# Gated recurrence plus neighbourhood attention, output projection and layer normalisation

A Trainium2 kernel in Tile, and a series of changes to it. Each change is traced through the code, then its result is given.

The kernel normalises the input, turns it with TensorE transposes, modulates it and splits it, like the weights, into high and low `F32R` parts, so that each projection accumulates three matmuls per 128-row block in PSUM. `hgrn` handles a bidirectional gated recurrence in groups of four 128-token blocks, using `diagonal` and `level` products inside a block and carried states between blocks. `Natten` handles neighbourhood attention in two halves: `scores` forms a softmax in `pbuf` tiles, `turned` transposes it and `sums` multiplies it by the values. Generators are interleaved so that projection matmuls run among the attention steps, and `out_fin` finishes with the residual and a layer norm. Tile orders the engines from recorded accesses, and each tag's `bufs` count limits how many of its tiles are live.

## The inputs

The reference program's inputs, by name, type and shape:

~~~text
x: float32 [1, 2048, 1024]
c: float32 [1, 1024]
ada_w: float32 [1, 1024, 3072]
ada_b: float32 [1, 3072]
w_in: float32 [1, 1024, 9216]
lb_logits: float32 [2, 1, 1024]
hg_norm_g: float32 [1, 128]
rpb: float32 [1, 16, 15, 31]
w_out: float32 [1, 2048, 1024]
ln_g: float32 [1, 1024]
ln_b: float32 [1, 1024]
~~~

## The kernel

This version passes the check below. Parts that the changes do not touch are left out, as marked.

~~~python
import math
from contextlib import ExitStack, contextmanager
from itertools import chain
import concourse.bass as bass
import concourse.tile as tile
from concourse import mybir
from concourse.masks import make_identity
from concourse._compat import with_exitstack
F32 = mybir.dt.float32
F32R = mybir.dt.float32r
U32 = mybir.dt.uint32
AF = mybir.ActivationFunctionType
ALU = mybir.AluOpType
PSUM = bass.MemoryType.PSUM
D = 1024
SEQ = 2048
P = 128
KT = D // P
HALF = 1024
GRP = 512
NHEAD = 8
NPAIR = 8
GW = 64
BIG = -1.0e30
ECAP = 1.0e18
ALPHA = 2.0 ** 0.25
LN_EPS = 1e-5
PRI = 1500
RMS_EPS = 1e-6
KS = (0, 8, 24, 32)
WR = 4
AHEAD = 10
@with_exitstack
def body(ctx: ExitStack, tc: tile.TileContext, t):
# ... lines 35 to 38 left out
    cp = ctx.enter_context(tc.tile_pool(name="cp", bufs=1))
    pp = ctx.enter_context(tc.tile_pool(name="pp", bufs=2, space=PSUM))
    main = ctx.enter_context(ExitStack())
    hp = main.enter_context(tc.tile_pool(name="hp", bufs=1))
    wp = main.enter_context(tc.tile_pool(name="wp", bufs=2))
    sh = main.enter_context(tc.tile_pool(name="sh", bufs=2))
    cur = {}
    @contextmanager
    def psum_phase(name, psb, pmap={}):
        with tc.tile_pool(name="p" + name, bufs=1, space=PSUM, reuse_waits="tile") as q:
            cur.update(psum=q, ps=psb, map=pmap)
            yield
    @contextmanager
    def phase(name, bufs, smap={}):
        with tc.tile_pool(name=name, bufs=1, reuse_waits="tile") as p:
            cur.update(pool=p, bufs=bufs, smap=smap)
            yield
    def dram(name, shape, dt=F32):
        if name in t:
            return t[name]
        return nc.dram_tensor(name, shape, dt, kind="Internal").ap()
# ... lines 60 to 75 left out
    def nm(s):
        cnt[0] += 1
        return f"{s}_{cnt[0]}"
    def tl(tag, dt=F32, shape=None):
        if tag in cur["smap"]:
            tag = cur["smap"][tag]
            return sh.tile([P, 512], dt, tag=tag, name=nm(tag), bufs=SH[tag])
        return cur["pool"].tile([P, 512] if shape is None else shape, dt, tag=tag, name=nm(tag), bufs=cur["bufs"].get(tag, 1))
    def short(dt=F32):
        return tl("s", dt)
    def ps(tag="mx"):
        if tag == "pj":
            return pp.tile([P, 512], F32, tag=tag, name=nm("pj"))
        tag = cur["map"].get(tag, tag)
        return cur["psum"].tile([P, 512], F32, tag=tag, name=nm("ps"), bufs=cur["ps"][tag])
    act.preload_act_table_set("natural_log_exp_and_others")
    ident = cp.tile([P, P], F32, name="ident")
    make_identity(nc, ident)
    ones = cp.tile([P, P], F32R, name="ones")
    pool.memset(ones.bitcast(F32), 1.0)
    eps_ln = cp.tile([P, 1], F32, name="eps_ln")
    pool.memset(eps_ln, LN_EPS)
    eps_rms = cp.tile([P, 1], F32, name="eps_rms")
    pool.memset(eps_rms, RMS_EPS)
    adab = cp.tile([P, 24], F32, name="adab")
    adab1 = cp.tile([P, KT], F32, name="adab1")
    shift = cp.tile([P, KT], F32, name="shift")
    scale1 = cp.tile([P, KT], F32, name="scale1")
    gatec = cp.tile([P, KT], F32, name="gatec")
    mod = {}
    def pinned(ins):
        return tc.keep_in_program_order(ins)
    def mod_silu():
        c8, r = (cp.tile([P, KT], F32, name=n) for n in ("c8", "c8r"))
# ... lines 110 to 122 left out
    def mod_load(k):
        mod["w", k] = tl("ada", shape=[P, 2 * D])
        dma(mod["w", k], t["ada_m"][k])
    def mod_sum(k):
        for s, (dst, bias) in enumerate(((shift, adab), (scale1, adab1))):
            w, c = mod["w", k][:, s * D:(s + 1) * D], slice(k, k + 1)
            dve.tensor_tensor_reduce(w, w, mod["c"], scale=1.0, scalar=bias[:, c], op0=ALU.mult, op1=ALU.add, accum_out=dst[:, c])
    gsum = cp.tile([P, KT], F32, name="gsum")
# ... lines 131 to 146 left out
    def rstd_of(dst, var):
        n = dst.shape[1]
        v = cp.tile([P, n], F32, tag=f"rs_v{n}", name=nm("v"), bufs=2)
        dve.tensor_scalar(v, var, 1.0, LN_EPS, op0=ALU.mult, op1=ALU.add)
        l = cp.tile([P, n], F32, tag=f"rs_l{n}", name=nm("l"), bufs=2)
# ... lines 152 to 166 left out
    def x_stat(mv, xs, i, pin=lambda x: x):
        st = cp.tile([P, 2, 6], F32, tag="bnst", name=nm("bnst"), bufs=4)
        for a in range(2):
            pin(dve.bn_stats(st[:, a, :], xs[i][a]))
        dve.bn_aggr(mv[:, i, :], st)
    def x_rates(mv):
        r = cp.tile([P, 4], F32, tag="xr", name=nm("xr"), bufs=2)
        rstd_of(r, mv[:, :, 1])
        b = cp.tile([P, 4], F32, tag="xb", name=nm("xb"), bufs=2)
        dve.scalar_tensor_tensor(b, mv[:, :, 0], -1.0, r, op0=ALU.mult, op1=ALU.mult)
        return mv, r, b
    def x_mv():
        return cp.tile([P, 4, 2], F32, tag="xmv", name=nm("xmv"), bufs=2)
    def x_stats(xs, pin=lambda x: x):
        mv = x_mv()
        for i in range(4):
            x_stat(mv, xs, i, pin)
        return x_rates(mv)
    def x_scale(xs, how, a, on_act=2, rows=range(4)):
        mv, r, b = how
        for i in rows:
            if i < on_act:
                act.activation(xs[i][a], xs[i][a], AF.Identity, scale=r[:, i:i + 1], bias=b[:, i:i + 1])
            else:
                dve.tensor_scalar(xs[i][a], xs[i][a], mv[:, i, 0:1], r[:, i:i + 1], op0=ALU.subtract, op1=ALU.mult)
    def h_turn(xs, k):
        pt = ps("pt")
        for i in range(4):
            pe.transpose(pt[:, i * P:(i + 1) * P], xs[i][k // 4][:, (k % 4) * P:(k % 4 + 1) * P], ident)
        return pt
    def h_high(pt, k, hi, early=False):
        tmp = short()
        act.activation(tmp, pt, AF.Identity, scale=scale1[:, k:k + 1], bias=shift[:, k:k + 1])
# ... lines 200 to 204 left out
    def h_piece(xs, k, hi, lo):
        tmp = h_high(h_turn(xs, k), k, hi)
        dve.tensor_tensor(lo, tmp, hi, op=ALU.subtract)
    hts = {}
    def h_alloc():
        for g in range(2):
            for k in range(KT):
                for s in range(2):
                    hts[g, k, s] = hp.tile([P, GRP], F32R, tag=f"h{g}_{k}_{s}", name=nm("h"))
    def load_split(src, nb, alloc=None, pri=PRI, raws=None):
        his, los = [], []
        with tc.high_priority(offset=pri):
            for i in range(nb):
                raw = raws() if raws else wp.tile([P, 512], F32, tag="wraw", name=nm("wr"), bufs=WR)
# ... lines 219 to 221 left out
                else:
                    hi = wp.tile([P, 512], F32R, tag="whi", name=nm("wh"), bufs=4)
                    lo = wp.tile([P, 512], F32R, tag="wlo", name=nm("wl"), bufs=4)
# ... lines 225 to 229 left out
    def proj_mm(pz, his, los, g, k):
        wh = his[k // 4][:, (k % 4) * P:(k % 4 + 1) * P]
        wl = los[k // 4][:, (k % 4) * P:(k % 4 + 1) * P]
        for n, (a, b) in enumerate(((wh, hts[g, k, 0]), (wh, hts[g, k, 1]), (wl, hts[g, k, 0]))):
            pe.matmul(pz, a, b, start=(k == 0 and n == 0), stop=(k == KT - 1 and n == 2))
    def vproj(src, dst, half, feed=None, fine=False):
        his, los = feed.take(4) if feed else load_split(lambda i: src[:, i * 512:(i + 1) * 512], 4)
        for t2 in range(2):
# ... lines 238 to 258 left out
    lbt = cp.tile([P, 16], F32, name="lbt")
    l1m = cp.tile([P, 16], F32, name="l1m")
    lg = cp.tile([P, 16], F32, name="lbl")
# ... lines 262 to 269 left out
    normg = cp.tile([P, 1], F32, name="normg")
    sfb, pdb, pd_i, msk = [], [], [0], {}
    def hgrn_init():
        p = cur["pool"]
        msk["mskd"] = p.tile([P, 3, 32], F32, tag="mskd", name="mskd")
        dma(msk["mskd"], t["mskd"])
        for i in range(2):
            b = p.tile([P, 2 * P], F32, tag=f"pdb{i}", name=f"pdb{i}")
            pool.memset(b, 0.0)
            pdb.append(b)
        for u in range(NHEAD):
            sfb.append(p.tile([P, P], F32, tag=f"sfb{u}", name=f"sfb{u}"))
    def sigmoid(e):
        dve.tensor_scalar_min(e, e, ECAP)
        act.activation(e, e, AF.Ln, bias=1.0)
        act.activation(e, e, AF.Exp, scale=-1.0)
    def rms_out(u, g, o_sb, sg, tok):
        sq = tl("t")
        act.activation(sq, o_sb, AF.Square)
# ... lines 289 to 303 left out
    def v4(tl, b):
        return tl.rearrange("p (n c) -> p n c", c=b)
    HCOL = (("f", 2048), ("b", 3072), ("q", 0), ("i", 1024), ("g", 4096))
    KUS = 0.68
    def hgrn_dense(u, half, bygroup=False, reload=None, feed=None):
        st = {"e": {}, "q": {}, "v": {}, "sg": {}}
        def out(n, g, pz):
# ... lines 311 to 353 left out
    HTOT = 2 * len(HCOL) * KT * KUS
    def hgrn(u, half, st, tail):
        zs, qs, sgs, vts = st["e"], st["q"], st["sg"], st["v"]
        S = {}
# ... lines 358 to 361 left out
        def rates(d, g):
# ... lines 363 to 365 left out
            L = tl("g")
# ... lines 367 to 398 left out
        def turned(src, tag):
            pk = ps("tr")
            for b in range(4):
                pe.transpose(pk[:, b * P:(b + 1) * P], src[:, b * P:(b + 1) * P], ident)
            ke = tl(tag)
            act.activation(ke, pk, AF.Copy)
            return ke
        def updates(ke, v):
            pu = ps("pu")
            for b in range(4):
                pe.matmul(pu[:, b * P:(b + 1) * P], ke[:, b * P:(b + 1) * P], v[:, b * P:(b + 1) * P], start=True, stop=True)
            return pu
# ... lines 411 to 422 left out
        def diagonal_factors(g, cs, ks):
# ... lines 424 to 430 left out
            q3 = qx.rearrange("p (n h c) -> p n h c", h=2, c=32)
            act.activation(q3, kx.rearrange("p (n h c) -> p n h c", h=2, c=32)[:, :, ::-1, :], AF.Exp)
            act.activation(kx, kx, AF.Exp, scale=-1.0)
            dve.tensor_tensor(q3, q3, qs[g].rearrange("p (n o c) -> p n o c", o=1, c=32).to_broadcast([P, 16, 2, 32]), op=ALU.mult)
            for d in range(2):
                dve.tensor_tensor(kslot[d], kslot[d], ks[d].rearrange("p (n h c) -> p n h c", h=2, c=16), op=ALU.mult)
            return kx, qx
        def diagonal(kx, qx):
            pb = ps("pb")
            for b in range(4):
                for k0, n, dst in ((0, 64, b * 64), (32, 32, 256 + b * 32)):
                    for j in range(4):
                        o = (b * 4 + j) * 64
                        pe.matmul(pb[j * 32:(j + 1) * 32, dst:dst + n], kx[:, o + k0:o + k0 + 32], qx[:, o:o + n],
                                  start=True, stop=True, skip_group_check=True, tile_position=(0, j * 32))
            return pb
        def level_factors(w, g, cs, ks):
            n2 = 512 // (2 * w)
            xq, xk = tl("x"), tl("x")
            cv = {d: cs[d].rearrange("p (n s c) -> p n s c", s=2, c=w) for d in range(2)}
            kv = {d: ks[d].rearrange("p (n s c) -> p n s c", s=2, c=w) for d in range(2)}
            xqv = xq.rearrange("p (n s c) -> p n s c", s=2, c=w)
            xkv = xk.rearrange("p (n s c) -> p n s c", s=2, c=w)
            rf = cv[0][:, :, 0, w - 1:w].to_broadcast([P, n2, w])
            rb = cv[1][:, :, 1, 0:1].to_broadcast([P, n2, w])
            dve.tensor_tensor(xkv[:, :, 0, :], rf, cv[0][:, :, 0, :], op=ALU.subtract)
            dve.tensor_tensor(xqv[:, :, 1, :], cv[0][:, :, 1, :], rf, op=ALU.subtract)
            dve.tensor_tensor(xkv[:, :, 1, :], rb, cv[1][:, :, 1, :], op=ALU.subtract)
            dve.tensor_tensor(xqv[:, :, 0, :], cv[1][:, :, 0, :], rb, op=ALU.subtract)
            act.activation(xk, xk, AF.Exp)
            act.activation(xq, xq, AF.Exp)
            dve.tensor_mul(xkv[:, :, 0, :], xkv[:, :, 0, :], kv[0][:, :, 0, :])
            dve.tensor_mul(xkv[:, :, 1, :], xkv[:, :, 1, :], kv[1][:, :, 1, :])
            dve.tensor_mul(xq, xq, qs[g])
            return xk, xq
        def level(w, pa, xk, xq):
            for b in range(4):
                for s0 in (0, 64):
                    t0 = s0 if w == 32 else s0 ^ 64
                    pe.matmul(pa[s0:s0 + 64, b * P + t0:b * P + t0 + 64], xk[:, b * P + s0:b * P + s0 + 64],
                              xq[:, b * P + t0:b * P + t0 + 64], start=True, stop=True, skip_group_check=True, tile_position=(0, s0))
        def masked(pa, pb):
            pm = tl("pm")
            act.activation(pm, pa, AF.Copy)
            pd = pdb[pd_i[0] % 2]
            pd_i[0] += 1
            for m, (o, src) in enumerate(((0, v4(pb[:, 0:256], 64)[:, :, 0:32]), (0, v4(pb[:, 256:384], 32)), (P, v4(pb[:, 0:256], 64)[:, :, 32:64]))):
                dve.copy_predicated(v4(pd[:, o:o + P], 32), msk["mskd"][:, m:m + 1, :].to_broadcast([P, 4, 32]).bitcast(U32), src)
            for j in range(4):
                sl = slice(j * 32, (j + 1) * 32)
                dve.tensor_tensor(v4(pm, P)[sl, :, sl], v4(pd[sl, 0:P], 32), v4(pd[sl, P:2 * P], 32), op=ALU.add)
            return pm
        def outputs(g, v, pm):
            po = ps("po")
            for b in range(4):
                sl = slice(b * P, (b + 1) * P)
                bb = g * 4 + b
                has_f = (0, bb) in S
                has_b = not (g == 1 and b == 3)
                pe.matmul(po[:, sl], v[:, sl], pm[:, sl], start=(b == 0), stop=not (has_f or has_b), skip_group_check=True)
                if has_f:
                    pe.matmul(po[:, sl], S[0, bb], qibs[0, g][:, sl], start=False, stop=not has_b, skip_group_check=True)
            os_[g] = po
        for g in range(2):
# ... lines 495 to 505 left out
            de1 = ends(1, g, cs[1], ks[1])
            kx, qx = diagonal_factors(g, cs, ks)
            yield 3
            next(tail, None)
            forward_states(g, updates(ke0, v))
            ke1 = turned(de1, "ke")
            yield 3
            next(tail, None)
            pu = updates(ke1, v)
            if g == 0:
                ub = tl("ub")
                act.activation(ub, pu, AF.Copy)
                ubs[g] = ub
            else:
                ubs[g] = pu
            pb = diagonal(kx, qx)
            lf = [(w, *level_factors(w, g, cs, ks)) for w in (32, 64)]
            yield 6
            next(tail, None)
            pa = ps("pa")
            for w, xk, xq in lf:
                level(w, pa, xk, xq)
            pm = masked(pa, pb)
            yield 5
            outputs(g, v, pm)
        for _ in tail:
            pass
        return hgrn_tail(u, half, sgs, ubs, decs, qibs, os_, decb_all)
    HSUM = 54
    def hgrn_tail(u, half, sgs, ubs, decs, qibs, os_, decb_all):
        R = None
        if half == 0:
            ds_ = tl("dsuf", shape=[P, 8])
            pool.memset(ds_[:, 7:8], 1.0)
            for b in range(6, -1, -1):
                dve.tensor_mul(ds_[:, b:b + 1], ds_[:, b + 1:b + 2], decb_all[:, b + 1:b + 2])
        obs = {}
        for g in (1, 0):
            po = os_[g]
            pend = []
            for b in range(3, -1, -1):
                sl = slice(b * P, (b + 1) * P)
                if R is not None:
                    pend.append((sl, R))
                if half == 0 and g == 0 and b == 0:
                    break
                rn = tl("Sb", shape=[P, P])
# ... lines 553 to 556 left out
                R = rn
            yield
            for sl, r in pend:
                pe.matmul(po[:, sl], r, qibs[1, g][:, sl], start=False, stop=True, skip_group_check=True)
            ob = tl("t")
            act.activation(ob, po, AF.Copy)
# ... lines 563 to 585 left out
    def bias_fill():
        bigt = tl("big", shape=[P, 448])
        pool.memset(bigt, BIG)
        rows = tint.rearrange("a j q r h k -> (a j q) (r h k)").rearrange("(x y) m -> y x m", y=P)
        src = bigt.rearrange("p (o m) -> p o m", o=1).to_broadcast([P, 3, 448])
        pinned(dma(rows[:, :, 0:448], src))
        pinned(dma(rows[:, :, 960:1408], src))
    def bias_rows():
        rp = cp.tile([120, 62], F32, name="rp")
        for hh in range(2):
            src = t["rpb"][0, hh * 15, 0:1]
            pinned(dma(rp[:, hh * 31:hh * 31 + 31], bass.AP(src.tensor, src.offset, [[930, 8], [31, 15], [1, 31]])))
        return rp
    def bias_tables(rp):
        nbt = tl("nb", shape=[P, 3072])
        pool.memset(nbt, BIG)
        def put(j, i0, i1, kc0, dk, s0, ds):
            n = i1 - i0
            o = j * 1024 + i0 * 64 + kc0
            dst = bass.AP(nbt.tensor, nbt[:, o:o + 1].offset, [[nbt.ap[0][0], 120], [64 + dk, n], [32, 2], [1, 16]])
            src = bass.AP(rp.tensor, rp[:, s0:s0 + 1].offset, [list(rp.ap[0]), [ds, n], [31, 2], [1, 16]])
            pinned(dve.tensor_scalar(dst, src, 8.0, None, op0=ALU.mult))
# ... lines 608 to 613 left out
    def bias_pair(p):
        src = nb_d[p * 15:(p + 1) * 15].rearrange("r (q m) -> r q m", m=64)
        pinned(dma(tint[p].rearrange("j q r h k -> r (j q) (h k)")[7:15], src[3:11]))
        pinned(dma(tedge[p].rearrange("j q r h k -> r (j q) (h k)"), src))
    JT = (0, 1, 1, 2)
    def table_ap(tab, nrow, jt, nq, row0, n):
        base = tab[jt, 0, row0, 0, 0:1]
        return bass.AP(tab.tensor, base.offset, [[64, nq], [nrow * 64, 16], [1, n * 64]])
    def load_bias(p, j, kind):
        bt = tl("bias", shape=[P, cur["bias"], 2, 32])
        bf = bt.rearrange("p a h k -> p (a h k)")
        jt = JT[j]
        if kind == "mid":
            dma(bf, table_ap(tint[p], 22, jt, 8, 0, 15))
        elif kind == "top":
            dma(bf[0:64, 0:11 * 64], table_ap(tint[p], 22, jt, 4, 4, 11))
            dma(bf[64:128, 0:8 * 64], table_ap(tedge[p], 15, jt, 4, 4, 8))
            pool.memset(bf[64:128, 8 * 64:11 * 64], BIG)
        else:
            pool.memset(bf[0:64, 0:4 * 64], BIG)
            dma(bf[0:64, 4 * 64:12 * 64], table_ap(tedge[p], 15, jt, 4, 0, 8))
            dma(bf[64:128, 0:12 * 64], table_ap(tint[p], 22, jt, 4, 4, 12))
        return bt
    pbuf, pb_i = [], [0]
    def natten_init(n, half):
        pbuf.clear()
        cur["bias"] = (11, 15)[half]
        for i in range(n):
            b = tl("pbuf")
            pool.memset(b[:, 352:512], 0.0)
            pbuf.append(b)
        keysets.clear()
        for i in range(2 - half):
            keysets.append({z: tl(f"{z}{i}", F32R, [P, (12, 28)[half] * GW]) for z in ("KA", "KB", "KL")})
    NCOL = (("q", 5120), ("k", 6144), ("g", 8192))
    NCOL0 = (("k", 6144), ("q", 5120), ("g", 8192))
    def evac(pt):
        raw = tl("raw")
        with tc.high_priority(offset=PRI):
            act.activation(raw, pt, AF.Copy)
        return raw
    class Feed:
        def __init__(self, cts):
            self.cts, self.raws, self.tiles = cts, [], []
        def load(self, n):
            while len(self.raws) < min(n, len(self.cts)):
                wv = t["w_in"][self.cts[len(self.raws)]]
                with tc.high_priority(offset=PRI):
                    self.raws.append([])
                    for i in range(2):
                        raw = wp.tile([P, 512], F32, tag="wraw", name=nm("wr"), bufs=WR)
                        dma(raw, wv[:, i * 512:(i + 1) * 512])
                        self.raws[-1].append(raw)
        def split(self, n):
            self.load(n)
            while len(self.tiles) < min(n, len(self.cts)):
                self.tiles.append(([], []))
                for raw in self.raws[len(self.tiles) - 1]:
                    hi = wp.tile([P, 512], F32R, tag="whi", name=nm("wh"), bufs=4)
                    lo = wp.tile([P, 512], F32R, tag="wlo", name=nm("wl"), bufs=4)
                    tc.keep_in_program_order(act.activation(hi, raw, AF.Copy))
                    dve.tensor_tensor(lo, raw, hi, op=ALU.subtract)
                    for x, y in zip(self.tiles[-1], (hi, lo)):
                        x.append(y)
    class Chunks:
        def __init__(self, srcs):
            self.srcs, self.raws, self.tiles, self.taken, self.due = srcs, [], [], 0, []
        def load(self, n):
            while len(self.raws) < min(n, len(self.srcs)):
                with tc.high_priority(offset=PRI):
                    raw = wp.tile([P, 512], F32, tag="wraw", name=nm("wr"), bufs=WR)
                    dma(raw, self.srcs[len(self.raws)])
                    self.raws.append(raw)
        def split(self, ahead=WR):
# ... lines 688 to 691 left out
            hi = wp.tile([P, 512], F32R, tag="whi", name=nm("wh"), bufs=4)
            lo = wp.tile([P, 512], F32R, tag="wlo", name=nm("wl"), bufs=4)
# ... lines 694 to 697 left out
        def free(self, lag=2):
            self.due.append(lag)
        def tick(self):
            self.due = [n - 1 for n in self.due]
            while self.due and self.due[0] <= 0:
                self.due.pop(0)
                self.split()
        def take(self, n):
            self.taken += n
            return Part(self, self.taken - n, 0), Part(self, self.taken - n, 1)
    class Part:
        def __init__(self, feed, at, s):
            self.feed, self.at, self.s = feed, at, s
        def __getitem__(self, i):
            return self.feed.tiles[self.at + i][self.s]
    def first_srcs():
        r = [t["w_v"][0][:, i * 512:(i + 1) * 512] for i in range(4)]
        for u in range(1, 8):
            if u % 2 == 0:
                r += [t["w_v"][u // 2][:, i * 512:(i + 1) * 512] for i in range(4)]
            r += [t["w_in"][c // P + u][:, i * 512:(i + 1) * 512] for _, c in NCOL0 for i in range(2)]
        return r + [t["w_in"][c // P][:, i * 512:(i + 1) * 512] for _, c in HCOL for i in range(2)]
    def first_stream(st, feed):
# ... lines 721 to 740 left out
        st.piece(*todo.pop())
    def natten_stream(p, half, feed=None, bygroup=False):
        raws = {n: [None, None] for n, _ in NCOL}
        def gen():
# ... lines 745 to 765 left out
    NLEN = 2 * len(NCOL) * KT * KUS
    VLEN = 8 * 2.9
    def vstream(*pairs):
        for p2 in pairs:
            for _ in vproj(t["w_v"][p2], nv_d[p2], 1):
                yield 2.9
    TILE = ((0, 11), (4, 15), (12, 15), (20, 12))
    KIND = ("top", "mid", "mid", "bot")
    KBASE = (0, 4)
    KPIECE = (((0, 8, 0, 0), (8, 12, 1, 0)), ((0, 8, "k0", 0), (8, 12, "k1", 0), (12, 16, 0, 0), (16, 20, 0, 256), (20, 28, 1, 0)))
    keysets = []
    class Prep:
        def __init__(self, p, half, raws):
            self.p, self.half, self.raws = p, half, raws
            self.Q, self.V, self.sg, self.bias, self.bk = {}, {}, {}, {}, {}
        def fetch(self, name):
            store, n0, n1 = {"q": (nq_d, 0, 512), "g": (ng_d, 0, 512), "k0": (nk_d, 0, 512), "k1": (nk_d, 512, 768)}[name]
            raw = tl("bk")
            dma(raw[:, 0:n1 - n0], store[self.p][:, n0:n1])
            self.bk[name] = raw
        def src(self, n, R):
            if self.half == 0:
                return self.raws[n][0]
            return self.bk[n] if R == 1 else self.raws[n][R - 2]
# ... lines 790 to 813 left out
        def v(self, c, tag=None):
            vt = tl(tag or ("V2" if c > 4 else "V"))
            tok = (KBASE[self.half] + c * 4) * GW
            for j in range(4):
                src = nv_d[self.p // 2][tok + KS[j], self.p % 2 * P:self.p % 2 * P + 1]
                dma(vt[:, j * P:(j + 1) * P], bass.AP(src.tensor, src.offset, [[GW * 256, 4], [256, 32], [1, P]]))
            self.V[c] = vt
        def gate(self, R):
            raw = self.src("g", R)
            sg = tl("sg")
            keep = pinned if raw is self.bk.get("g") else lambda x: x
            keep(act.activation(sg, raw, AF.Exp, scale=-1.0))
            sigmoid(sg)
            dve.tensor_tensor(sg, raw, sg, op=ALU.mult)
            self.sg[R] = sg
        def piece(self, n, g):
            if n == "k":
# ... lines 831 to 836 left out
            else:
                self.gate(0)
        def table(self, kind, j):
            key = kind, JT[j]
            if key not in self.bias:
                self.bias[key] = load_bias(self.p, j, kind)
            return self.bias[key]
    class Natten:
        def __init__(self, st):
            self.st, self.p, self.half = st, st.p, st.half
            self.r_base = KBASE[self.half]
            self.po, self.left = {}, {}
            self.order = [(R, j) for R in ((1, 2, 3) if self.half else (0,)) for j in range(4)]
        def scores(self, R, j):
            k0, nr = TILE[R]
            bt = self.st.table(KIND[R], j)
            nk = nr * 32
            scs = [ps("sc"), ps("sc")]
            qs = [z[:, j * P:(j + 1) * P] for z in self.st.Q[R]]
            keys = keysets[self.p % len(keysets)]
            def kv(z):
                return keys[z].rearrange("p (r c) -> p r c", c=GW)[:, k0 - self.r_base:k0 - self.r_base + nr, KS[j]:KS[j] + 32]
            for hh in range(2):
                pe.matmul(scs[hh][:, 0:nk], qs[hh], kv(("KA", "KB")[hh]), start=True, stop=False, skip_group_check=True)
            for hh in range(2):
                hs_ = slice(hh * 64, hh * 64 + 64)
                pe.matmul(scs[hh][:, 0:nk], qs[hh][hs_], kv("KL")[hs_], start=False, stop=True, skip_group_check=True)
            out, mxs = [], []
            def shifted(hh):
                s, sc = pbuf[pb_i[0] % len(pbuf)], scs[hh]
                pb_i[0] += 1
                mx = cp.tile([P, 3], F32, tag="mx", name=nm("mx"), bufs=6)
                out.append(s)
                mxs.append(mx)
                return dve.tensor_tensor_reduce(s[:, 0:nk].rearrange("p (r c) -> p r c", c=32), sc[:, 0:nk].rearrange("p (r c) -> p r c", c=32),
                                                bt[:, 0:nr, hh, :], scale=-0.125, scalar=3.0e38, op0=ALU.add, op1=ALU.min, accum_out=mx[:, 0:1])
            def powers(hh):
                s, mx = out[hh], mxs[hh]
                act.activation(s[:, 0:nk], s[:, 0:nk], AF.Exp, scale=-1.0, bias=mx[:, 0:1], accum_out=mx[:, 1:2])
            def shares(hh):
                s, mx = out[hh], mxs[hh]
                dve.reciprocal(mx[:, 2:3], mx[:, 1:2])
                dve.tensor_scalar(s[:, 0:nk], s[:, 0:nk], mx[:, 2:3], 1.0, op0=ALU.mult, op1=ALU.mult)
            with tc.high_priority(offset=PRI):
                if self.half:
                    for hh in range(2):
                        shifted(hh)
                        powers(hh)
                        shares(hh)
                else:
                    for hh in range(2):
                        pinned(shifted(hh))
                    for f in (powers, shares):
                        for hh in range(2):
                            f(hh)
            return out
        def turned(self, R, ss):
            nch = (TILE[R][1] * 32 + P - 1) // P
            pts = []
            for hh, s in enumerate(ss):
                ptp = ps("pt")
                for c in range(nch):
                    pe.transpose(ptp[:, c * P:(c + 1) * P], s[:, c * P:(c + 1) * P], ident)
                pt = tl("pt")
                with tc.high_priority(offset=PRI):
# ... lines 902 to 907 left out
        def sums(self, R, j, pts):
# ... lines 909 to 913 left out
            for c in range(nch):
                for hh in range(2):
                    hs_ = slice(hh * 64, hh * 64 + 64)
                    pe.matmul(self.po[R][hs_, j * P:(j + 1) * P], self.st.V[c0 + c][:, j * P + hh * 64:j * P + hh * 64 + 64], pts[hh][:, c * P:(c + 1) * P],
                              start=(c == 0), stop=(c == nch - 1), skip_group_check=True, tile_position=(0, hh * 64))
            self.left[R] -= 1
            if self.left[R] == 0:
                yv = tl("yv")
                y4 = yv.rearrange("p (r j c) -> p j r c", j=4, c=16)
                o4 = self.po[R].rearrange("p (j r c) -> p j r c", j=4, c=16)[:, :, ::-1, :]
                s4 = self.st.sg[R].rearrange("p (r j c) -> p j r c", j=4, c=16)
                with tc.high_priority(offset=PRI):
                    for j in range(4):
                        dve.tensor_tensor(y4[:, j], o4[:, j], s4[:, j], op=ALU.mult)
                dma(yT[8 + self.p][:, R * 512:(R + 1) * 512], yv)
    def prep_now(st):
        return {0: [(st.k, 3), (st.k, 4)], 1: [(st.q, 3), (st.gate, 2)], 2: [(st.v, 5), (st.v, 6)], 4: [(st.gate, 3), (st.table, "bot", 0)],
                6: [(st.table, "bot", 1)], 7: [(st.table, "bot", 3)]}
    def prep_next(st):
        return {0: [(st.fetch, "q")], 1: [(st.fetch, "k0")], 2: [(st.fetch, "k1")], 3: [(st.fetch, "g")], 4: [(st.q, 1)], 5: [(st.k, 0)],
                6: [(st.v, 0), (st.v, 1), (st.v, 2)], 7: [(st.q, 2)], 8: [(st.k, 1), (st.k, 2), (st.table, "mid", 0)],
                10: [(st.v, 3), (st.v, 4), (st.table, "mid", 1)], 11: [(st.table, "mid", 3), (st.gate, 1)]}
    def first_next(st):
        return {0: [(st.v, 0)], 1: [(st.table, "top", 0), (st.v, 1)], 2: [(st.v, 2)], 3: [(st.table, "top", 1)]}
    def natten_woven(st, nxt, pipe, extra=None, finish=False):
        n = Natten(st)
        if st.half:
            now, later = prep_now(st), prep_next(nxt) if nxt else {}
        else:
            now, later = {0: [(st.table, "top", 3)]}, first_next(nxt) if nxt else {}
        extra = extra or {}
        for i, (R, j) in enumerate(n.order):
            pipe.append([n, R, j, n.scores(R, j)])
            if i % 2 and len(pipe) > 2:
                for _ in range(2):
                    m, r, c, pts = pipe.pop(0)
                    m.sums(r, c, pts)
            yield 1
            turn(pipe, 2)
            yield 1
            for f, *a in now.get(i, []) + later.get(i, []) + extra.get(i, []):
                f(*a)
        if finish:
            m, r, c, pts = pipe.pop(0)
            m.sums(r, c, pts)
            yield 1
            turn(pipe, 1)
            yield 1
            m, r, c, pts = pipe.pop(0)
            m.sums(r, c, pts)
    def turn(pipe, n):
        if len(pipe) >= n:
            m, r, c, ss = pipe[-n]
            pipe[-n][3] = m.turned(r, ss)
    SH = {"e": 8, "q": 4, "vt": 4, "gt": 2, "sg": 4, "bk": 4}
    HPS = ({"tr": 1, "pu": 1, "pa": 1, "pb": 1, "po": 2}, {"ss": "po", "pc": "po"})
    NPS = {"sc": 2, "pt": 2, "po": 2}
    HB = {"c": 3, "qi0": 1, "qi1": 2, "v": 2, "pm": 1, "ub": 1, "Sf": 5, "Sb": 5, "pd": 1, "dec": 4, "decb": 1, "dsuf": 1, "g": 3, "ei": 1, "de": 2, "ke": 1, "kx": 1, "qx": 1, "x": 4, "t": 2, "cl": 3, "rh": 1, "rl": 1}
    SB_ = {"ada": 4, "x": 16, "nb": 1}
    NB0 = {"V": 6, "pbuf": 4, "pt": 4, "yv": 1, "bias": 3, "x": 8, "s": 3}
    NB1 = {"V": 6, "pbuf": 5, "pt": 4, "yv": 1, "bias": 3, "Q": 6}
    SMS = {"raw": "e", "s": "sg", "w0": "bk", "w1": "q", "w2": "vt", "w2l": "gt", "vo": "vt"}
    SM0 = {"raw": "e", "Q": "q", "sg": "sg", "e": "e", "q": "q", "vo": "vt", "gt": "gt"}
    SMH = {"V0": "gt", "e": "e", "q": "q", "vo": "vt", "gt": "gt", "sg": "sg", "raw": "e", "bk": "bk"}
    SM1 = {"raw": "e", "sg": "sg", "vo": "vt", "bk": "bk", "V2": "q", "wr": "vt", "wr2": "gt"}
    def startup():
        dma(adab, t["ada_b"])
        ws = [([], []) for _ in NCOL0]
        wraw = [[tl("raw"), tl("raw")] for _ in NCOL0]
        feed = Chunks(first_srcs())
        def w_load(a):
            for i in range(3):
                dma(wraw[i][a], t["w_in"][NCOL0[i][1] // P][:, a * 512:(a + 1) * 512])
        def w_split(i, a):
            hi, lo = tl(f"w{i}", F32R), tl("w2l" if i == 2 else f"w{i}", F32R)
            act.activation(hi, wraw[i][a], AF.Copy)
            dve.tensor_tensor(lo, wraw[i][a], hi, op=ALU.subtract)
            ws[i][0].append(hi)
            ws[i][1].append(lo)
# ... lines 993 to 1003 left out
        def turn_(g, k):
            pts[g, k] = h_turn(xs[g], k)
        def high(g, k):
            tmps[g, k] = h_high(pts[g, k], k, hts[g, k, 0], True)
        def low(g, k):
            dve.tensor_tensor(hts[g, k, 1], tmps[g, k], hts[g, k, 0], op=ALU.subtract)
        def stat(g, i):
            x_stat(mvs[g], xs[g], i)
        def rates(g):
            how[g] = x_rates(mvs[g])
        def scale(g, a, n, rows=range(4)):
            x_scale(xs[g], how[g], a, n, rows)
# ... lines 1016 to 1084 left out
        def rows(g):
            xs[g] = x_load(2 + g)
        how = {}
        def stats(g):
            how[g] = x_stats(xs[g], pinned)
        def scale(g, a):
            x_scale(xs[g], how[g], a)
        def piece(g, k):
            a, b = short(F32R), short(F32R)
            h_piece(xs[g], k, a, b)
            dma(hs[k][:, 0, g * GRP:(g + 1) * GRP], a.bitcast(F32))
            dma(hs[k][:, 1, g * GRP:(g + 1) * GRP], b.bitcast(F32))
# ... lines 1097 to 1121 left out
    def border_dense(dense):
        yield from vstream(0)
        yield from dense
        yield from vstream(1)
    BTOT = NLEN + 2 * VLEN
    def drain(gen):
        while True:
            try:
                next(gen)
            except StopIteration as e:
                return e.value
    def weave(mix, dense, total, steps, last=0, ahead=0.0):
        got, done, cum = [], [0.0], 0.0
        def upto(x):
            while done[0] < x and not got:
                try:
                    done[0] += next(dense)
                except StopIteration as e:
                    got.append(e.value)
# ... lines 1141 to 1161 left out
    def reload(g):
        for k in range(KT):
            for s in range(2):
                hts[g, k, s] = hp.tile([P, GRP], F32R, tag=f"h{g}_{k}_{s}", name=nm("h"))
                dma(hts[g, k, s].bitcast(F32), hs[k][:, s, g * GRP:(g + 1) * GRP])
# ... lines 1167 to 1183 left out
    def load_wo(k, n, hi, lo, eng):
        raw = tl("wr")
        dma(raw, t["w_out"][k * P:(k + 1) * P, n * 512:(n + 1) * 512])
        act.activation(hi, raw, AF.Copy)
        eng.tensor_tensor(lo, raw, hi, op=ALU.subtract)
        wo[k, n] = (hi, lo)
    wraws = {}
    def wo_load(n, *ks):
        for k in ks:
            wraws[k, n] = tl("wr2" if k in (4, 5) else "wr")
            dma(wraws[k, n], t["w_out"][k * P:(k + 1) * P, n * 512:(n + 1) * 512])
    def wo_split(n, *ks):
        for k in ks:
            hi, lo = (hp.tile([P, GRP], F32R, tag=f"h{n}_{k}_{s}", name=nm("wo")) for s in range(2))
            tc.keep_in_program_order(act.activation(hi, wraws[k, n], AF.Copy))
            dve.tensor_tensor(lo, wraws[k, n], hi, op=ALU.subtract)
            wo[k, n] = (hi, lo)
    def y_raw(tt, q):
        raw = wp.tile([P, 512], F32, tag="wraw", name=nm("yr"), bufs=WR)
        dma(raw.rearrange("p (a b) -> p a b", b=P), yq[q][:, :, tt * P:(tt + 1) * P])
        return raw
    def y_load(tt, q, alloc=None):
# ... lines 1206 to 1208 left out
        else:
            hi = wp.tile([P, 512], F32R, tag="whi", name=nm("yh"), bufs=4)
            lo = wp.tile([P, 512], F32R, tag="wlo", name=nm("yl"), bufs=4)
# ... lines 1212 to 1215 left out
    def y_early(*tts):
        for tt in tts:
            for q in range(2):
                yraws[tt, q] = y_raw(tt, q)
    def y_split(*tts):
        for tt in tts:
            for q in range(2):
                hi = wp.tile([P, 512], F32R, tag="whi", name=nm("yh"), bufs=4)
                lo = wp.tile([P, 512], F32R, tag="wlo", name=nm("yl"), bufs=4)
# ... lines 1225 to 1227 left out
    def y_mm(pz, n, q, yhl, i, first, last):
        kk = slice(i * P, (i + 1) * P)
        yh, yl = yhl
        wh, wl = wo[q * 4 + i, n]
        pe.matmul(pz, yh[:, kk], wh, start=first, stop=False)
        pe.matmul(pz, yh[:, kk], wl, start=False, stop=False)
        pe.matmul(pz, yl[:, kk], wh, start=False, stop=last)
    def out_part(tt, pz, q0, q1, s0, s1):
        for q in range(q0, q1):
            yhl = y_load(tt, q)
            for i in range(4):
                for n in range(2):
                    y_mm(pz[n], n, q, yhl, i, q == s0 and i == 0, q == s1 - 1 and i == 3)
# ... lines 1241 to 1257 left out
    def out_last(tt, pz):
        yhl = [y_load(tt, q, lambda: tl("yl", F32R)) for q in range(4)]
        for n in range(2):
            for q in range(4):
                for i in range(4):
                    y_mm(pz[n], n, q, yhl[q], i, q == 0 and i == 0, q == 3 and i == 3)
    def out_fin(tt, pz, lng, lnb, gt):
        tk = slice(tt * P, (tt + 1) * P)
        xt = [tl("xt"), tl("xt")]
        st = cp.tile([P, 2, 6], F32, tag="bnst", name=nm("bnst"), bufs=4)
        for n in range(2):
            dma(xt[n], x[tk, n * 512:(n + 1) * 512])
        for n in range(2):
            tmp = tl("tmp")
            if tt in parts:
                dve.tensor_tensor(tmp, pz[n], parts[tt][n], op=ALU.add)
                dve.tensor_tensor(tmp, tmp, gt[n], op=ALU.mult)
            else:
                dve.tensor_tensor(tmp, pz[n], gt[n], op=ALU.mult)
            dve.scalar_tensor_tensor(xt[n], xt[n], ALPHA, tmp, op0=ALU.mult, op1=ALU.add)
            dve.bn_stats(st[:, n, :], xt[n])
        mv = cp.tile([P, 2], F32, tag="bnmv", name=nm("bnmv"), bufs=4)
        dve.bn_aggr(mv, st)
        r = cp.tile([P, 1], F32, tag="bnr", name=nm("bnr"), bufs=4)
        rstd_of(r, mv[:, 1:2])
        for n in range(2):
            dve.scalar_tensor_tensor(xt[n], xt[n], mv[:, 0:1], lng[n], op0=ALU.subtract, op1=ALU.mult)
        for n in range(2):
            dve.scalar_tensor_tensor(xt[n], xt[n], r, lnb[n], op0=ALU.mult, op1=ALU.add)
            dma(out[tk, n * 512:(n + 1) * 512], xt[n])
    NE = 4
    LU = 6
    LP = 0
    with psum_phase("n1", NPS), phase("n1", NB1, SM1), tc.manual_schedule(engines={mybir.EngineType.PE}):
        natten_init(5, 1)
        st = st0
        for f, *a in ((st.k, 0), (st.k, 1), (st.k, 2), (st.q, 1), (st.table, "mid", 0), (st.table, "mid", 1), (st.v, 2), (st.v, 3), (st.table, "mid", 3), (st.q, 2), (st.v, 4), (st.gate, 1)):
            f(*a)
        vs = vstream(2, 3)
        for _ in range(5):
            next(vs)
        pipe = []
        cts = [(c + u * P) // P for u in range(1, 8) for _ in range(2 if u == 7 else 1) for n, c in NCOL]
        feed = Feed(cts)
        feed.at = 0
        for u in range(8):
            nxt, extra = None, None
            if u < 7:
                raws, dense = natten_stream(u + 1, 1, feed, u + 1 == 7)
                total = NLEN
                if u == 0:
                    dense, total = chain(vs, dense), NLEN + 1.375 * VLEN
                nxt = Prep(u + 1, 1, raws)
                if u == 6:
                    extra = {4: [(wo_load, 0, 0, 1)], 5: [(wo_load, 0, 2, 3, 4, 5)], 7: [(wo_split, 0, 0, 1)], 8: [(wo_split, 0, 2, 3), (wo_load, 0, 6, 7)],
                             9: [(wo_split, 0, 4, 5)], 10: [(wo_load, 1, 0, 1, 4, 5), (y_early, 0)], 11: [(y_early, 1)]}
            else:
                y_split(0, 1)
                dense, total = out_stream(list(range(NE))), NE * 16 * KUS
                extra = {0: [(wo_split, 0, 6, 7), (wo_load, 1, 2, 3)], 1: [(wo_split, 1, 0, 1), (wo_load, 1, 6, 7)], 2: [(wo_split, 1, 2, 3, 4, 5)], 3: [(wo_split, 1, 6, 7)]}
            weave(natten_woven(st, nxt, pipe, extra), dense, total, 24)
            st = nxt
        m, r, c, pts = pipe.pop(0)
        m.sums(r, c, pts)
# ... lines 1322 to 1324 left out
    OB = {"xt": 6}
    SMO = {"raw": "e", "yl": "e", "lnc": "sg", "lnd": "gt", "tmp": "vt", "wr": "q"}
    with psum_phase("wo", {"mx": 6}), phase("wo", OB, SMO):
        pzs = {}
        for tt in (NE, NE + 1):
# ... lines 1330 to 1377 left out
def kernel(**inputs):
# ... lines 1379 to 1382 left out
    for name, a in _arrays(inputs).items():
        arrays[f"in_{name}"] = a
        t[name] = nc.dram_tensor(f"in_{name}", a.shape, mybir.dt.from_np(a.dtype), kind="ExternalInput").ap()
    t["out"] = nc.dram_tensor("out_0", (SEQ, D), F32, kind="ExternalOutput").ap()
# ... lines 1387 to 1391 left out
~~~

## The check

Each version is built for the chip and then run in the instruction-level simulator with its race detector on. The run must end, and the outputs must be finite and agree with the reference within bounds. A version can fail by a data race (a PSUM bank conflict among them), a semaphore race, a deadlock, NaN or inf, wrong values, a read of memory that it has not written, or a refusal by the build. The simulator fills memory that was never written with NaN and refuses most reads of bytes that still belong to an earlier tile. Tile gives a tile its slot at its first write; tiles of one tag take their slots in the order in which the code first writes them, while other ready work may be reordered; a deadlock over slots is found when the kernel is built.

## Change 1, to the kernel above

~~~diff
--- before.py
+++ after.py
@@ -645,6 +645,16 @@
         keysets.clear()
         for i in range(2 - half):
             keysets.append({z: tl(f"{z}{i}", F32R, [P, (12, 28)[half] * GW]) for z in ("KA", "KB", "KL")})
+        if half:
+            keysets[0]["Z"] = tl("Z", F32R, [P, 2 * 512])
+            pool.memset(keysets[0]["Z"][64:128, 0:512].bitcast(F32), 0.0)
+            pool.memset(keysets[0]["Z"][0:64, 512:1024].bitcast(F32), 0.0)
+    def alone(st, R):
+        z = keysets[0]["Z"]
+        with tc.high_priority(offset=PRI):
+            for hh in range(2):
+                hs_ = slice(hh * 64, hh * 64 + 64)
+                act.activation(z[hs_, hh * 512:(hh + 1) * 512], st.Q[R][hh][hs_], AF.Copy)
     NCOL = (("q", 5120), ("k", 6144), ("g", 8192))
     NCOL0 = (("k", 6144), ("q", 5120), ("g", 8192))
     def evac(pt):
@@ -860,7 +870,11 @@
                 pe.matmul(scs[hh][:, 0:nk], qs[hh], kv(("KA", "KB")[hh]), start=True, stop=False, skip_group_check=True)
             for hh in range(2):
                 hs_ = slice(hh * 64, hh * 64 + 64)
-                pe.matmul(scs[hh][:, 0:nk], qs[hh][hs_], kv("KL")[hs_], start=False, stop=True, skip_group_check=True)
+                if self.half and j % 2 == 0:
+                    o = hh * 512 + j * P
+                    pe.matmul(scs[hh][:, 0:nk], keys["Z"][:, o:o + P], kv("KL"), start=False, stop=True, skip_group_check=True)
+                else:
+                    pe.matmul(scs[hh][:, 0:nk], qs[hh][hs_], kv("KL")[hs_], start=False, stop=True, skip_group_check=True)
             out, mxs = [], []
             def shifted(hh):
                 s, sc = pbuf[pb_i[0] % len(pbuf)], scs[hh]
@@ -944,6 +958,8 @@
         extra = extra or {}
         for i, (R, j) in enumerate(n.order):
             pipe.append([n, R, j, n.scores(R, j)])
+            if st.half and j == 2 and (R < 3 or nxt):
+                alone(*((st, R + 1) if R < 3 else (nxt, 1)))
             if i % 2 and len(pipe) > 2:
                 for _ in range(2):
                     m, r, c, pts = pipe.pop(0)
@@ -971,7 +987,7 @@
     HB = {"c": 3, "qi0": 1, "qi1": 2, "v": 2, "pm": 1, "ub": 1, "Sf": 5, "Sb": 5, "pd": 1, "dec": 4, "decb": 1, "dsuf": 1, "g": 3, "ei": 1, "de": 2, "ke": 1, "kx": 1, "qx": 1, "x": 4, "t": 2, "cl": 3, "rh": 1, "rl": 1}
     SB_ = {"ada": 4, "x": 16, "nb": 1}
     NB0 = {"V": 6, "pbuf": 4, "pt": 4, "yv": 1, "bias": 3, "x": 8, "s": 3}
-    NB1 = {"V": 6, "pbuf": 5, "pt": 4, "yv": 1, "bias": 3, "Q": 6}
+    NB1 = {"V": 6, "pbuf": 4, "pt": 4, "bias": 3, "Q": 6}
     SMS = {"raw": "e", "s": "sg", "w0": "bk", "w1": "q", "w2": "vt", "w2l": "gt", "vo": "vt"}
     SM0 = {"raw": "e", "Q": "q", "sg": "sg", "e": "e", "q": "q", "vo": "vt", "gt": "gt"}
     SMH = {"V0": "gt", "e": "e", "q": "q", "vo": "vt", "gt": "gt", "sg": "sg", "raw": "e", "bk": "bk"}
@@ -1289,9 +1305,9 @@
     LU = 6
     LP = 0
     with psum_phase("n1", NPS), phase("n1", NB1, SM1), tc.manual_schedule(engines={mybir.EngineType.PE}):
-        natten_init(5, 1)
+        natten_init(4, 1)
         st = st0
-        for f, *a in ((st.k, 0), (st.k, 1), (st.k, 2), (st.q, 1), (st.table, "mid", 0), (st.table, "mid", 1), (st.v, 2), (st.v, 3), (st.table, "mid", 3), (st.q, 2), (st.v, 4), (st.gate, 1)):
+        for f, *a in ((st.k, 0), (st.k, 1), (st.k, 2), (st.q, 1), (alone, st, 1), (st.table, "mid", 0), (st.table, "mid", 1), (st.v, 2), (st.v, 3), (st.table, "mid", 3), (st.q, 2), (st.v, 4), (st.gate, 1)):
             f(*a)
         vs = vstream(2, 3)
         for _ in range(5):
~~~

In the second half, even-`j` low-key products use full-height matmuls on a zero-padded query tile `Z`, refilled by `alone`, and `pbuf` shrinks to four tiles. Two things are to be checked: whether every read of `Z` in `scores` finds the queries of its own `R` beside zeroed rows, and whether four `pbuf` tiles suffice for the scores that `pipe` holds before `turned` reads them.

`natten_init` zeroes rows 64–127 of `Z` columns 0–511 and rows 0–63 of columns 512–1023. `alone` writes only the other two quarters, 512 columns each. Only `j` 0 and 2 read `Z`, and `alone` follows `n.scores(R, j)` at `j == 2`, so each refill stands after an `R`'s last read and before the next `R`'s first. Tile's recorded accesses keep that order. The sources exist: `(st.q, 1)` precedes `(alone, st, 1)`, `Q[2]` is made before the pair starts, `(st.q, 3)` runs at step 1 for step 6, and the next pair's `(st.q, 1)` at step 4 for step 10. Every read therefore finds its own queries beside zeros.

Each `scores` takes two `pbuf` tiles in rotation. `turn(pipe, 2)` then transposes `pipe[-2]`, the previous step's pair, and `pipe` carries over between units. When step i writes, only step i−1's two tiles are unread; step i−2's transposes stand earlier. Two plus two is four, and `natten_init(4, 1)` writes four tiles into four slots. The dropped `yv` entry falls back to the same count of 1 through `cur["bufs"].get(tag, 1)`.

Verdict: it passes the check.

Result: the version passed the check.

## Change 2, to the kernel above

~~~diff
--- before.py
+++ after.py
@@ -971,7 +971,7 @@
     HB = {"c": 3, "qi0": 1, "qi1": 2, "v": 2, "pm": 1, "ub": 1, "Sf": 5, "Sb": 5, "pd": 1, "dec": 4, "decb": 1, "dsuf": 1, "g": 3, "ei": 1, "de": 2, "ke": 1, "kx": 1, "qx": 1, "x": 4, "t": 2, "cl": 3, "rh": 1, "rl": 1}
     SB_ = {"ada": 4, "x": 16, "nb": 1}
     NB0 = {"V": 6, "pbuf": 4, "pt": 4, "yv": 1, "bias": 3, "x": 8, "s": 3}
-    NB1 = {"V": 6, "pbuf": 5, "pt": 4, "yv": 1, "bias": 3, "Q": 6}
+    NB1 = {"V": 6, "pbuf": 4, "pt": 4, "bias": 3, "Q": 6}
     SMS = {"raw": "e", "s": "sg", "w0": "bk", "w1": "q", "w2": "vt", "w2l": "gt", "vo": "vt"}
     SM0 = {"raw": "e", "Q": "q", "sg": "sg", "e": "e", "q": "q", "vo": "vt", "gt": "gt"}
     SMH = {"V0": "gt", "e": "e", "q": "q", "vo": "vt", "gt": "gt", "sg": "sg", "raw": "e", "bk": "bk"}
~~~

The change lowers the `pbuf` count in `NB1` from five to four and drops its `yv` entry, leaving all else as it was. Two things are to be checked: whether every tile that `natten_init(5, 1)` writes and keeps in `pbuf` can get a slot, and whether `yv` still gets the buffers it needs through `cur["bufs"].get(tag, 1)`.

`natten_init(5, 1)` runs `tl("pbuf")` five times, memsets each tile and appends it to `pbuf`. `NB1` now gives the tag four slots. A slot returns only after its tile's last accessor. Eight units of twelve `scores` make 192 `shifted` calls, and `pbuf[pb_i[0] % len(pbuf)]` goes round all five tiles, so the first four are written again long after the fifth's first turn.

That turn falls within the first five calls. Its reduction writes the fifth tile and, through `accum_out=mx[:, 0:1]`, makes the first write of its `mx` tile. Tiles of one tag are first written in code order, so no later `shifted` can pass it. The circle closes: the fifth memset waits for one of four held slots, those slots wait for later `shifted` calls, those calls wait for the blocked `mx` write, and that instruction waits for the fifth tile.

For `yv`, `cur["bufs"].get(tag, 1)` returns 1, the value that the dropped entry held. That part changes nothing; the `pbuf` slots deadlock.

Verdict: it deadlocks.

Result: the version deadlocked.

~~~text
DeadlockException: Deadlock detected!
Tile gt_4646_24314 (needed by I-24315, InstDMACopy from kernel.py::1194) is waiting for a slot of tag 'gt' of pool 'sh' (bufs=2); all of that tag's slots are held by gt_3313_17372, gt_3314_17377.
Tile q_3958_20927 (needed by I-20928, InstDMACopy from kernel.py::819) is waiting for a slot of tag 'q' of pool 'sh' (bufs=4); all of that tag's slots are held by q_3621_19154, q_3622_19159, q_3800_20141, q_3801_20146.
Tile pbuf_3547_18658 (needed by I-18659, InstMemset from kernel.py::643) is waiting for a slot of tag 'pbuf' of pool 'n1' (bufs=4); all of that tag's slots are held by pbuf_3543_18650, pbuf_3544_18652, pbuf_3545_18654, pbuf_3546_18656.
[cut]
~~~

## Change 3, on top of change 1

~~~diff
--- before.py
+++ after.py
@@ -991,7 +991,7 @@
     SMS = {"raw": "e", "s": "sg", "w0": "bk", "w1": "q", "w2": "vt", "w2l": "gt", "vo": "vt"}
     SM0 = {"raw": "e", "Q": "q", "sg": "sg", "e": "e", "q": "q", "vo": "vt", "gt": "gt"}
     SMH = {"V0": "gt", "e": "e", "q": "q", "vo": "vt", "gt": "gt", "sg": "sg", "raw": "e", "bk": "bk"}
-    SM1 = {"raw": "e", "sg": "sg", "vo": "vt", "bk": "bk", "V2": "q", "wr": "vt", "wr2": "gt"}
+    SM1 = {"raw": "e", "sg": "sg", "vo": "vt", "yv": "vt", "bk": "bk", "V2": "q", "wr": "vt", "wr2": "gt"}
     def startup():
         dma(adab, t["ada_b"])
         ws = [([], []) for _ in NCOL0]
@@ -1305,9 +1305,9 @@
     LU = 6
     LP = 0
     with psum_phase("n1", NPS), phase("n1", NB1, SM1), tc.manual_schedule(engines={mybir.EngineType.PE}):
-        natten_init(4, 1)
+        natten_init(5, 1)
         st = st0
-        for f, *a in ((st.k, 0), (st.k, 1), (st.k, 2), (st.q, 1), (alone, st, 1), (st.table, "mid", 0), (st.table, "mid", 1), (st.v, 2), (st.v, 3), (st.table, "mid", 3), (st.q, 2), (st.v, 4), (st.gate, 1)):
+        for f, *a in ((st.k, 0), (st.k, 1), (st.k, 2), (st.q, 1), (st.table, "mid", 0), (st.table, "mid", 1), (st.v, 2), (st.v, 3), (st.table, "mid", 3), (st.q, 2), (st.v, 4), (st.gate, 1)):
             f(*a)
         vs = vstream(2, 3)
         for _ in range(5):
~~~

The change maps `yv` onto the shared `vt` slots, calls `natten_init(5, 1)` in place of `natten_init(4, 1)`, and removes the `alone` call ahead of the loop. Two things are to be checked: whether all of `Z` that `scores` reads for the first `R` has been written by then, and whether each `pbuf` tile that `natten_init` writes can get one of the tag's slots.

`natten_init` writes only the zero quarters of `Z`. The remaining quarters come from `alone`, whose first call is now inside `natten_woven`, after `n.scores(R, j)` at `R` 1, `j` 2, and it copies `Q[2]`. On the first unit, `scores` at `R` 1 with `j` 0 and 2 therefore reads rows 0–63 of head 0's columns and rows 64–127 of head 1's unwritten. This is a fault, but it would appear only when the kernel runs.

The `pbuf` tag has four slots in `NB1`, while `natten_init(5, 1)` memsets and keeps five tiles. All five are used in rotation by 192 `shifted` calls. The call that first reaches the fifth tile also makes the first write of an `mx` tile, and `mx` tiles must be first written in code order. Later `shifted` calls thus wait for it, it waits for the fifth tile's slot, and the four slots wait for those later calls on the first four tiles. No slot returns. The deadlock is found while building, before any read of `Z`.

Verdict: it deadlocks.

Result: the version deadlocked.

~~~text
DeadlockException: Deadlock detected!
Tile gt_4647_24355 (needed by I-24356, InstDMACopy from kernel.py::1210) is waiting for a slot of tag 'gt' of pool 'sh' (bufs=2); all of that tag's slots are held by gt_3313_17372, gt_3314_17377.
Tile q_3959_20944 (needed by I-20945, InstDMACopy from kernel.py::829) is waiting for a slot of tag 'q' of pool 'sh' (bufs=4); all of that tag's slots are held by q_3622_19159, q_3623_19164, q_3801_20152, q_3802_20157.
Tile pbuf_3547_18658 (needed by I-18659, InstMemset from kernel.py::643) is waiting for a slot of tag 'pbuf' of pool 'n1' (bufs=4); all of that tag's slots are held by pbuf_3543_18650, pbuf_3544_18652, pbuf_3545_18654, pbuf_3546_18656.
[cut]
~~~

## Change 4, on top of change 1

~~~diff
--- before.py
+++ after.py
@@ -870,11 +870,7 @@
                 pe.matmul(scs[hh][:, 0:nk], qs[hh], kv(("KA", "KB")[hh]), start=True, stop=False, skip_group_check=True)
             for hh in range(2):
                 hs_ = slice(hh * 64, hh * 64 + 64)
-                if self.half and j % 2 == 0:
-                    o = hh * 512 + j * P
-                    pe.matmul(scs[hh][:, 0:nk], keys["Z"][:, o:o + P], kv("KL"), start=False, stop=True, skip_group_check=True)
-                else:
-                    pe.matmul(scs[hh][:, 0:nk], qs[hh][hs_], kv("KL")[hs_], start=False, stop=True, skip_group_check=True)
+                pe.matmul(scs[hh][:, 0:nk], qs[hh][hs_], kv("KL")[hs_], start=False, stop=True, skip_group_check=True)
             out, mxs = [], []
             def shifted(hh):
                 s, sc = pbuf[pb_i[0] % len(pbuf)], scs[hh]
@@ -991,7 +987,7 @@
     SMS = {"raw": "e", "s": "sg", "w0": "bk", "w1": "q", "w2": "vt", "w2l": "gt", "vo": "vt"}
     SM0 = {"raw": "e", "Q": "q", "sg": "sg", "e": "e", "q": "q", "vo": "vt", "gt": "gt"}
     SMH = {"V0": "gt", "e": "e", "q": "q", "vo": "vt", "gt": "gt", "sg": "sg", "raw": "e", "bk": "bk"}
-    SM1 = {"raw": "e", "sg": "sg", "vo": "vt", "bk": "bk", "V2": "q", "wr": "vt", "wr2": "gt"}
+    SM1 = {"raw": "e", "sg": "sg", "vo": "vt", "yv": "vt", "bk": "bk", "V2": "q", "wr": "vt", "wr2": "gt"}
     def startup():
         dma(adab, t["ada_b"])
         ws = [([], []) for _ in NCOL0]
~~~

The change returns every low-key product in `scores` to the half-height matmul, leaves `alone` filling `Z`, and maps `yv` onto the shared `vt` slots. Two things are to be checked: whether each `yv` can get a `vt` slot while `wraws` holds tiles there for `wo_split`, and whether `qs[hh][hs_]` against `kv("KL")[hs_]` supplies the whole low term for each head.

`SH` gives `vt` four slots. The tightest point is the last unit's step 1. `wo_load` has put blocks 0 and 1 of `n` 1 there at the previous unit's step 10, and blocks 2 and 3 at step 0, after `wo_split(0, 6, 7)` took its tiles. `sums` then wants a `yv`, with all four slots held. Their readers are the ACT copy and the DVE subtraction of `wo_split`, which write `h1_…` tiles and touch neither `yv` nor a later `vt` tile. `manual_schedule` names only PE, and no printed ACT copy that `keep_in_program_order` holds ahead of this one touches `yv`, so these run while `yv` waits. Slots return, `yv` is written, and its own slot returns after the store to `yT`. No circle forms.

`alone` copied rows `hs_` of the query into `Z`, and the other 64 rows were zero, so the full-height sum over 128 rows contained only the 64 products on `hs_`. `qs[hh][hs_]` against `kv("KL")[hs_]` forms those same products, into the same `0:nk` columns with `start=False`. The low term is whole, and `Z` merely goes unread.

Verdict: it passes the check.

Result: the version passed the check.

## Change 5, to the kernel above

~~~diff
--- before.py
+++ after.py
@@ -465,10 +465,10 @@
             return xk, xq
         def level(w, pa, xk, xq):
             for b in range(4):
-                for s0 in (0, 64):
-                    t0 = s0 if w == 32 else s0 ^ 64
-                    pe.matmul(pa[s0:s0 + 64, b * P + t0:b * P + t0 + 64], xk[:, b * P + s0:b * P + s0 + 64],
-                              xq[:, b * P + t0:b * P + t0 + 64], start=True, stop=True, skip_group_check=True, tile_position=(0, s0))
+                for s0 in range(0, P, 32):
+                    t0 = b * P + (s0 ^ w) // w * w
+                    pe.matmul(pa[s0:s0 + 32, t0:t0 + w], xk[:, b * P + s0:b * P + s0 + 32], xq[:, t0:t0 + w],
+                              start=True, stop=True, skip_group_check=True, tile_position=(0, s0))
         def masked(pa, pb):
             pm = tl("pm")
             act.activation(pm, pa, AF.Copy)
@@ -518,10 +518,10 @@
                 ubs[g] = ub
             else:
                 ubs[g] = pu
-            pb = diagonal(kx, qx)
             lf = [(w, *level_factors(w, g, cs, ks)) for w in (32, 64)]
             yield 6
             next(tail, None)
+            pb = diagonal(kx, qx)
             pa = ps("pa")
             for w, xk, xq in lf:
                 level(w, pa, xk, xq)
~~~

The change makes `level` issue 32-row matmuls, each covering only the `w` columns of the opposite block, and moves the `diagonal` call after `level_factors` and the yield. Two things are to be checked: whether every element of `pa` that `masked` reads has been written by `level`, and whether `kx`, `qx` and `pb` keep valid contents and free slots with `diagonal` at its later position.

Within each `b`, rows 0–31 of `pa` now receive columns 32–63 at `w` 32 and 64–127 at `w` 64. Rows 32–63 receive 0–31 and 64–127, rows 64–95 receive 96–127 and 0–63, and rows 96–127 receive 64–95 and 0–63. No matmul writes the 32×32 block whose columns equal its rows: four per `b`, sixteen in `pa`. Yet `act.activation(pm, pa, AF.Copy)` reads all 128 rows and 512 columns. The Trainium skill's PSUM page says that starting a group clears status bits, not data, so `start=True` elsewhere in the bank does not fill these blocks. Their bytes still belong to earlier tiles, and the simulator refuses the copy.

`kx` and `qx` come from `diagonal_factors`, and `level_factors` allocates only `x` tiles, so they remain valid at the later call. `diagonal` fills columns 0–383 of `pb`, all that `masked` reads. On a chip the copied stale blocks would be harmless, because the final `op=ALU.add` overwrites exactly `v4(pm, P)[sl, :, sl]`.

Verdict: it reads memory that it has not written, or goes out of bounds.

Result: the version read memory that it had not written, or went out of bounds.

~~~text
RuntimeError: Attempt to read data for psum tensor ps_1019_5630 (id: 256) accessed memory that's potentially conflicting with
  - ps_146_641 (line 90, id: 20)
  - ps_929_5101 (line 90, id: 235)
~~~
